# A change to a kernel

A Trainium2 kernel in raw Bass. Each change is traced through the code before it is run; then its result is given, and at the end why.

## The inputs

From the reference program:

~~~python
D_MODEL = 1024
BATCH = 1
SEQ = 512
DEPTH = 1
HEAD_DIM = 64
MOBA_HEADS = 8
MOBA_BLOCK = 256
MOBA_TOPK = 3
SWA_Q_HEADS = 8
SWA_KV_HEADS = 2
SWA_WINDOW = 128
N_REL_BUCKETS = 32
REL_MAX_DISTANCE = 2048
D_FF = 4 * D_MODEL
Q_CHUNK = 128
NORM_EPS = 1e-6
MOBA_WIDTH = MOBA_HEADS * HEAD_DIM
SWA_Q_WIDTH = SWA_Q_HEADS * HEAD_DIM
SWA_KV_WIDTH = SWA_KV_HEADS * HEAD_DIM
N_ATTN_HEADS = MOBA_HEADS + SWA_Q_HEADS
IN_WIDTH = 3 * MOBA_WIDTH + SWA_Q_WIDTH + 2 * SWA_KV_WIDTH + 2 * D_MODEL
kernel_name = "hybrid_moba_swa_gated_block"
_drawn_inputs = setup_inputs
def setup_inputs(seed: int = 0) -> dict:
    key = jax.random.key(seed)
    ks = jax.random.split(key, 20)
    f32 = jnp.float32
    nrm = lambda k, shape, s: jax.random.normal(k, shape, f32) * s
    return {
        "x": nrm(ks[0], (BATCH, SEQ, D_MODEL), 1.0),
        "rel_bias": nrm(ks[1], (N_REL_BUCKETS, N_ATTN_HEADS), 0.5),
        "g_mix": 1.0 + nrm(ks[2], (DEPTH, D_MODEL), 0.02),
        "w_in": nrm(ks[3], (DEPTH, D_MODEL, IN_WIDTH), D_MODEL ** -0.5),
        "b_gate": nrm(ks[4], (DEPTH, 2 * D_MODEL), 0.02),
        "q_norm_a": 1.0 + nrm(ks[5], (DEPTH, HEAD_DIM), 0.02),
        "k_norm_a": 1.0 + nrm(ks[6], (DEPTH, HEAD_DIM), 0.02),
        "q_norm_b": 1.0 + nrm(ks[7], (DEPTH, HEAD_DIM), 0.02),
        "k_norm_b": 1.0 + nrm(ks[8], (DEPTH, HEAD_DIM), 0.02),
        "sinks": nrm(ks[9], (DEPTH, SWA_Q_HEADS), 0.5),
        "w_branch_a": nrm(ks[10], (DEPTH, MOBA_WIDTH, D_MODEL), MOBA_WIDTH ** -0.5),
        "w_branch_b": nrm(ks[11], (DEPTH, SWA_Q_WIDTH, D_MODEL), SWA_Q_WIDTH ** -0.5),
        "w_out": nrm(ks[12], (DEPTH, D_MODEL, D_MODEL), D_MODEL ** -0.5),
        "g_ffn": 1.0 + nrm(ks[13], (DEPTH, D_MODEL), 0.02),
        "w_ff1": nrm(ks[14], (DEPTH, D_MODEL, D_FF), D_MODEL ** -0.5),
        "w_ff2": nrm(ks[15], (DEPTH, D_FF, D_MODEL), D_FF ** -0.5),
    }
def setup_inputs(seed=0):
    import zlib
    import numpy as np
    out = dict(_drawn_inputs(seed))
    spreads = {}
    factors = {'g_mix': 8.0,
     'b_gate': 8.0,
     'q_norm_a': 8.0,
     'k_norm_a': 8.0,
     'q_norm_b': 8.0,
     'k_norm_b': 8.0,
     'sinks': 29.841,
     'g_ffn': 8.669}
    for name, (base, spread) in spreads.items():
        noise = np.random.default_rng([zlib.crc32(name.encode()), seed]).standard_normal(out[name].shape)
        drawn = base * np.exp(spread * noise) if base else spread * noise
        out[name] = __import__('jax').numpy.asarray(drawn.astype(out[name].dtype))
    for name, factor in factors.items():
        out[name] = (out[name] * factor).astype(out[name].dtype)
    return out
~~~

## The kernel

This version passes the check below. Parts that the changes do not touch are left out, as marked.

~~~python
import numpy as np
import concourse.bass as bass
from concourse import mybir
from contextlib import ExitStack
D, S, HD, DFF = 1024, 512, 64, 4096
P = 128
KT = D // P
QT = S // P
NBUCKET, MAXDIST, WINDOW = 32, 2048, 128
EPS = 1e-6
MASK = -1e30
NH = 16
KV_B, V_B = 0, 5
N_QKV, N_GATE, N_BRANCH, N_OUT = 18, 16, 8, 8
G_GATE = N_QKV
G_BRANCH = G_GATE + N_GATE
G_OUT = G_BRANCH + N_BRANCH
G_FF = G_OUT + N_OUT
CHUNKS = 4
PER_CHUNK = 16
N_SLABS = G_FF + CHUNKS * PER_CHUNK
LATE = G_BRANCH + 2
LOOP_FROM = LATE + 2
RAW, WS = 4, 2
FIRST = 2
N_REST = KT // FIRST - 1
WARM_UP = 10
QKV_KIND = ["k", "q", "q", "q", "q", "v"] + ["k", "q"] * 4 + ["v"] * 4
QKV_TILE = [0, 1, 2, 3, 4, 0] + [5, 9, 6, 10, 7, 11, 8, 12] + [1, 2, 3, 4]
K_SLAB = {t: g for g, t in enumerate(QKV_TILE) if QKV_KIND[g] == "k"}
Y_B, Y_A = 1, 9
C_MIX, C_FFN, C_BGATE, C_NORM, C_SINK, N_PAR = 0, 8, 16, 32, 36, 44
T_A, T_B, N_TAB = 0, 640, 1024
P_BASE = [0, 128, 384, 768]
def norm_column(slab):
    return C_NORM + (0 if slab < V_B else 2) + (QKV_KIND[slab] == "q")
def build(nc, x_t, slabs, params, table, onehot, tab_dram, out):
    F32, R = mybir.dt.float32, mybir.dt.float32r
    ALU, ACT = mybir.AluOpType, mybir.ActivationFunctionType
    ctx = ExitStack()
    with ctx:
        def sb(name, shape, dt):
            return ctx.enter_context(nc.sbuf_tensor(name, shape, dt))
        def sem(name):
            return ctx.enter_context(nc.semaphore(name))
        w_raw = sb("w_raw", [P, RAW, D], F32)
        w_hi, w_lo = sb("w_hi", [P, WS, D], R), sb("w_lo", [P, WS, D], R)
        x_hi, x_lo = sb("x_hi", [P, KT, S], R), sb("x_lo", [P, KT, S], R)
        qk_hi, qk_lo = sb("qk_hi", [P, 13, S], R), sb("qk_lo", [P, 13, S], R)
        even, odd = qk_hi, qk_lo
# ... lines 51 to 64 left out
        bank = [ctx.enter_context(nc.psum_tensor(f"bank{i}", [P, 512], F32)) for i in range(8)]
# ... lines 66 to 76 left out
        tmp_a, tmp_b = probs[:, 0:S], probs[:, S:2 * S]
        arrived = [sem(f"slab_arrived{i}") for i in range(RAW)]
        x_arrived = [sem(f"x_arrived{i}") for i in range(KT)]
        par_arrived = sem("par_arrived")
        tab_arrived = sem("tab_arrived")
# ... lines 82 to 85 left out
        par_ready = sem("par_ready")
        w_hi_ready, w_lo_ready = sem("w_hi_ready"), sem("w_lo_ready")
        slab_done = sem("slab_done")
        acc_read = sem("acc_read")
        x_hi_ready, x_lo_ready = sem("x_hi_ready"), sem("x_lo_ready")
        xsq_ready, xsum_ready = sem("xsq_ready"), sem("xsum_ready")
        first_arrived = [sem("first_arrived0"), sem("first_arrived1")]
        first_ready = sem("first_ready")
        rest_ready = sem("rest_ready")
        ms_done, ms_ready, r_root_ready, r_ready = (sem(n) for n in ("ms_done", "ms_ready", "r_root_ready", "r_ready"))
        tab_done, tab_copied = sem("tab_done"), sem("tab_copied")
# ... lines 97 to 111 left out
        m_hi_ready, m_lo_ready = sem("m_hi_ready"), sem("m_lo_ready")
        x2_arrived = [sem(f"x2_arrived{i}") for i in range(KT)]
        x1_hi_ready, x1_lo_ready = sem("x1_hi_ready"), sem("x1_lo_ready")
        x1sq_ready, x1sum_ready = sem("x1sq_ready"), sem("x1sum_ready")
# ... lines 116 to 120 left out
        def qk_count(slab):
            return sum(kind != "v" for kind in QKV_KIND[:slab])
        def v_count(slab):
            return sum(kind == "v" for kind in QKV_KIND[:slab])
        def read(g):
            return g - N_QKV + 1
        def acc(g):
            return bank[{3: 5, 4: 6, 5: 7}.get(g, g % 3)]
        N_QK, N_V = qk_count(N_QKV), v_count(N_QKV)
        def key_tiles(i, qt):
            return QT - 1 - qt, min(2, qt + 1) if i < 8 else qt + 1
        def order(i, qt):
            return QT * i + (QT - 1 - qt)
        HALVES = [(3, 2), (1, 0)]
        EVEN, ODD = slice(0, HD), slice(HD, P)
        def k_tile(t):
            return t - 4 if t else 0
        def y_tile(i):
            return (Y_B + i // 2) if i < 8 else (Y_A + i // 2 - 4)
        def branch_banks(n):
            return (bank[2], bank[1]) if n % 2 else (bank[0], bank[3])
        def y_part(i):
            return store[0:HD, 15, :] if i < NH - 2 else bias_m[0:HD, 0, :]
        def y_rows(i):
            return slice(HD * (i % 2), HD * (i % 2) + HD)
        HALF_TOKENS = [slice(0, S // 2), slice(S // 2, S)]
        block = ctx.enter_context(nc.Block())
        @block.sync
        def _(sp):
            def load_slab(g):
                if g >= RAW:
                    if g < RAW + 2:
                        sp.wait_ge(first_ready, g - RAW + 1)
                    if g > RAW:
                        sp.wait_ge(w_lo_ready, g - RAW)
                    else:
                        sp.wait_ge(rest_ready, N_REST)
                sp.dma_start(w_raw[:, g % RAW, :], slabs[g]).then_inc(arrived[g % RAW], 16)
            def load_first(g):
                sp.dma_start(w_raw[:, g, 0:FIRST * P], slabs[g][:, 0:FIRST * P]).then_inc(first_arrived[g], 16)
            def load_rest(g):
                sp.dma_start(w_raw[:, g, FIRST * P:D], slabs[g][:, FIRST * P:D]).then_inc(arrived[g], 16)
            def load_bias(i):
                if i >= 2:
                    sp.wait_ge(max_ready, QT * (i - 1))
                else:
                    sp.wait_ge(tab_stored, 16)
                at, n = (T_B, 2 * P) if i < 8 else (T_A, S)
                src = bass.AP(tensor=tab_dram.tensor, offset=i * N_TAB + at, ap=[[1, P], [1, n]])
                sp.dma_start(bias_m[:, i % 2, 0:n], src).then_inc(bias_arrived[i % 2], 16)
            sp.dma_start(par[:, :], params).then_inc(par_arrived, 16)
            for k in range(KT):
                sp.dma_start(store[:, k, :], x_t[k]).then_inc(x_arrived[k], 16)
                if k == 0:
                    load_first(0)
                if k == 1:
                    load_rest(0)
            load_first(1)
            load_rest(1)
            sp.dma_start(hot, onehot).then_inc(tab_arrived, 16)
            sp.dma_start(tabw[0:NBUCKET, :], table).then_inc(tab_arrived, 16)
            for g in range(2, G_FF):
                if g == 14:
                    sp.wait_ge(tab_copied, 2)
                    sp.dma_start(tab_dram, tab).then_inc(tab_stored, 16)
                if g == 16:
                    load_bias(0)
                    load_bias(1)
                if 2 <= g - 22 < NH:
                    load_bias(g - 22)
                if G_BRANCH + 6 <= g < G_OUT + 6:
                    n = g - G_BRANCH - 6
                    sp.wait_ge(acc_read, read(G_BRANCH + n))
                    sp.dma_start(store[:, n, :], x_t[n]).then_inc(x2_arrived[n], 16)
                load_slab(g)
            with sp.Fori(0, CHUNKS) as c:
                for k in range(PER_CHUNK):
                    g = sp.snap(c * PER_CHUNK + (G_FF + k))
                    sp.wait_ge(w_lo_ready, c * PER_CHUNK + (G_FF + k - RAW))
                    sp.dma_start(w_raw[:, (G_FF + k) % RAW, :],
                                 slabs[bass.ds(g, 1)].rearrange("a p n -> (a p) n")
                                 ).then_inc(arrived[(G_FF + k) % RAW], 16)
            for n in range(KT - 1):
                sp.wait_ge(out_ready, n + 1)
                sp.dma_start(out[n], store[:, 8 + n, :]).then_inc(out_stored, 16)
            for h, part in enumerate(HALF_TOKENS):
                sp.wait_ge(out_ready, KT + h)
                sp.dma_start(out[KT - 1][:, part], store[:, 8 + KT - 1, part]).then_inc(out_stored, 16)
            sp.wait_ge(out_stored, 16 * (KT + 1))
        @block.gpsimd
        def _(pool):
            pool.memset(ident[:, :], 0.0).then_inc(ident_ready, 1)
            pool.wait_ge(ident_ready, 1)
            pool.affine_select(out=ident[:, :], in_=ident[:, :], compare_op=ALU.not_equal, fill=1.0,
                               base=0, pattern=[[-1, P]], channel_multiplier=1).then_inc(ident_ready, 1)
            def split_lo(g, count):
                pool.wait_ge(w_hi_ready, count)
                pool.tensor_tensor(w_lo[:, g % WS, :], w_raw[:, g % RAW, :],
                                   w_hi[:, g % WS, :].bitcast(F32), ALU.subtract).then_inc(w_lo_ready, 1)
            for g in range(2):
                pool.wait_ge(w_hi_ready, 2 * g + 2)
                for k in range(FIRST, KT, FIRST):
                    part = slice(P * k, P * (k + FIRST))
                    pool.tensor_tensor(w_lo[:, g, part], w_raw[:, g, part], w_hi[:, g, part].bitcast(F32),
                                       ALU.subtract).then_inc(w_lo_ready if g and k + FIRST == KT else rest_ready, 1)
            def qk_split_lo(g, s):
                t, n = QKV_TILE[g], qk_count(g)
                pool.wait_ge(qk_hi_ready, n + 1)
                pool.wait_ge(w_lo_ready, s)
                if QKV_KIND[g] == "q":
                    lo_even, lo_odd = even[ODD, t, :], odd[EVEN, t, :]
                else:
                    kt = k_tile(t)
                    lo_even, lo_odd = k_lo[EVEN, kt, :], k_lo[ODD, kt, :]
                pool.tensor_tensor(lo_even, pre[n % 2][EVEN, :], even[EVEN, t, :].bitcast(F32),
                                   ALU.subtract).then_inc(even_lo_ready, 1)
                pool.wait_ge(even_lo_ready, n + 1)
                pool.tensor_tensor(lo_odd, pre[n % 2][ODD, :], odd[ODD, t, :].bitcast(F32),
                                   ALU.subtract).then_inc(qk_lo_ready, 1)
                pool.wait_ge(qk_lo_ready, n + 1)
            for s in range(2, LOOP_FROM):
                if s != LATE:
                    split_lo(s, s + 3)
                g = s - 4 if s <= V_B + 3 else s - 3
                if 0 <= g < N_QKV and QKV_KIND[g] != "v":
                    qk_split_lo(g, s)
            with pool.Fori(0, (N_SLABS - LOOP_FROM) // RAW) as c:
                for k in range(RAW):
                    split_lo(LOOP_FROM + k, c * RAW + (LOOP_FROM + k + 3))
        @block.scalar
        def _(act):
            def split_hi(g, c=None):
                at = 0 if c is None else c * PER_CHUNK
                act.wait_ge(arrived[g % RAW], 16 * (g // RAW + 1) + (0 if c is None else c * (16 * PER_CHUNK // RAW)))
                if g >= WS:
                    act.wait_ge(slab_done, at + (g - WS + 1))
                act.activation(w_hi[:, g % WS, :], w_raw[:, g % RAW, :], ACT.Copy).then_inc(w_hi_ready, 1)
            def hi_part(g, part, loaded):
                act.wait_ge(loaded, 16)
                act.activation(w_hi[:, g, part], w_raw[:, g, part], ACT.Copy).then_inc(w_hi_ready, 1)
            act.preload_act_table_set("natural_log_exp_and_others")
            act.wait_ge(par_arrived, 16)
            for k in range(KT):
                if k == 1:
                    hi_part(0, slice(0, FIRST * P), first_arrived[0])
                if k == 2:
                    hi_part(0, slice(FIRST * P, D), arrived[0])
                act.wait_ge(x_arrived[k], 16)
                act.activation(x_hi[:, k, :], store[:, k, :], ACT.Copy,
                               scale=par[:, C_MIX + k:C_MIX + k + 1]).then_inc(x_hi_ready, 1)
            hi_part(1, slice(0, FIRST * P), first_arrived[1])
            hi_part(1, slice(FIRST * P, D), arrived[1])
            for k in range(KT):
                if k == 3:
                    split_hi(2)
                if k > 4:
                    act.wait_ge(xsum_ready, k - 4)
                act.activation(xsq[k % 4] if k else x_sum, store[:, k, :], ACT.Square).then_inc(xsq_ready, 1)
            def qkv_square(g):
                if QKV_KIND[g] != "v":
                    n = qk_count(g)
                    act.wait_ge(slab_done, g + 1)
                    if n:
                        act.wait_ge(sq_lo_ready, n)
                        act.wait_ge(ss_done, n)
                    act.activation(sq_hi, acc(g)[:, :], ACT.Square).then_inc(sq_ready, 1)
                    act.activation(sq, acc(g)[:, :], ACT.Square).then_inc(sq_ready, 1)
            def power(out_, square, in_, ready, count):
                act.activation(out_, in_, ACT.Ln).then_inc(ready, 1)
                act.wait_ge(ready, count - 2)
                act.activation(out_, out_, ACT.Exp, scale=-0.5).then_inc(ready, 1)
                act.wait_ge(ready, count - 1)
                act.activation(square, out_, ACT.Square).then_inc(ready, 1)
            def qkv_hi(g):
                t = QKV_TILE[g]
                if QKV_KIND[g] != "v":
                    act.wait_ge(pre_ready, qk_count(g) + 1)
                    n = qk_count(g) % 2
                    act.activation(even[EVEN, t, :], pre[n][EVEN, :], ACT.Copy)
                    act.activation(odd[ODD, t, :], pre[n][ODD, :], ACT.Copy).then_inc(qk_hi_ready, 1)
                else:
                    act.wait_ge(vt_done, v_count(g) + 1)
                    act.activation(v_parts[:, t, :, 0::2, :],
                                   bank[5][:, :].rearrange("p (t e d) -> p t e d", t=QT, e=2),
                                   ACT.Copy).then_inc(v_hi_ready, 1)
            def qkv_root(g):
                if QKV_KIND[g] != "v":
                    n = qk_count(g)
                    act.wait_ge(ss_read, n + 1)
                    if n:
                        act.wait_ge(fix_ready, 2 * n)
                    power(root, root_sq, mean_sq, root_ready, 3 * n + 3)
            for g in range(N_QKV):
                if g and QKV_KIND[g - 1] == "v":
                    qkv_hi(g - 1)
                if g == 1:
                    split_hi(3)
                if g == 2:
                    qkv_square(3)
                elif g not in (3, 4, 7):
                    qkv_square(g)
                if g in (2, 3, 5):
# ... lines 323 to 331 left out
                if g == 4:
                    act.wait_ge(ms_ready, 1)
                    power(r_root, r_root_sq, r_inv_sq, r_root_ready, 3)
                    split_hi(7)
                if g and QKV_KIND[g - 1] != "v":
                    qkv_hi(g - 1)
                if g == 6:
# ... lines 339 to 341 left out
            def exps(i, half):
                act.wait_ge(neg_ready, 2 * i + half + 1)
                for qt in HALVES[half]:
                    n = P * key_tiles(i, qt)[1]
                    s = probs[:, P_BASE[qt]:P_BASE[qt] + n]
                    act.activation(s, s, ACT.Exp, bias=neg[:, qt:qt + 1],
                                   accum_out=den[:, qt:qt + 1]).then_inc(exp_ready, 1)
                if i < 8:
                    a = HALVES[half][1]
                    act.activation(sink_e[:, a:a + 2], neg[:, a:a + 2], ACT.Exp,
                                   bias=par[:, C_SINK + i:C_SINK + i + 1]).then_inc(sink_ready, 1)
            def probs_t_hi(i, qt):
                n = order(i, qt)
                k0, nk = key_tiles(i, qt)
                act.wait_ge(pt_done, n + 1)
                act.activation(pt_hi[:, k0:k0 + nk, P * qt:P * qt + P],
                               bank[6 - n % 2][:, 0:P * nk].rearrange("p (k q) -> p k q", k=nk),
                               ACT.Copy).then_inc(pt_hi_ready, 1)
            def gate(n):
                for j in (n, 8 + n):
                    act.wait_ge(acc_read, read(G_GATE + j))
                    act.activation(store[:, j, :], store[:, j, :], ACT.Sigmoid,
                                   bias=par[:, C_BGATE + j:C_BGATE + j + 1]).then_inc(gate_ready, 1)
            def y_hi(i):
                act.wait_ge(y_sum_ready, i + 1)
                act.activation(qk_hi[:, y_tile(i), :], y_both[:, :], ACT.Copy).then_inc(y_hi_ready, 1)
            exps(0, 0)
            qkv_hi(N_QKV - 1)
            exps(0, 1)
            for i in range(NH):
# ... lines 372 to 377 left out
                probs_t_hi(i, 0)
                if i and i % 2 == 0:
                    y_hi(i - 1)
                if i + 1 < NH:
# ... lines 382 to 394 left out
            for n in range(N_OUT):
# ... lines 396 to 401 left out
                act.activation((tmp_a, tmp_b)[n % 2] if n else r_all[:, :], store[:, n, :],
                               ACT.Square).then_inc(x1sq_ready, 1)
            def up(j, c, last=False):
                g = G_FF + j
                at = c * PER_CHUNK
                act.wait_ge(slab_done, at + (g + 1))
                act.activation(tmp_a, bank[g % 2][:, :], ACT.Relu).then_inc(relu_ready, 1)
                if isinstance(c, int):
                    split_hi(g + 2 + c * PER_CHUNK)
                else:
                    split_hi(g + 2, c)
                act.wait_ge(acc_read, at + read(g))
                act.activation(x_hi[:, j, :], tmp_b, ACT.Copy).then_inc(u_hi_ready, 1)
# ... lines 415 to 418 left out
                for n in range(8):
                    split_hi(G_FF + 8 + n + 2, c)
            for j in range(8):
                up(j, CHUNKS - 1)
            for n in range(6):
                split_hi(N_SLABS - 8 + n + 2)
        @block.vector
        def _(dve):
            dve.memset(ones[:, :], 1.0 / D).then_inc(const_ready, 1)
            for a in range(2):
                for b in range(2):
                    last = dve.memset(head_ones[HD * a:HD * (a + 1), HD * b:HD * (b + 1)].bitcast(F32),
                                      1.0 / HD if a == b else 0.0)
            last.then_inc(const_ready, 1)
            dve.memset(tabw[NBUCKET:NBUCKET + 1, :], MASK).then_inc(const_ready, 1)
            dve.wait_ge(par_arrived, 16)
            for a in (1, 3):
                col = par[:, C_NORM + a:C_NORM + a + 1]
                dve.tensor_scalar(col, col, HD ** -0.5, None, ALU.mult).then_inc(par_ready, 1)
            def split_first(g):
                part = slice(0, FIRST * P)
                dve.wait_ge(w_hi_ready, 2 * g + 1)
                dve.tensor_tensor(w_lo[:, g, part], w_raw[:, g, part], w_hi[:, g, part].bitcast(F32),
                                  ALU.subtract).then_inc(first_ready, 1)
            for k in range(KT):
                if k == 1:
                    split_first(0)
                dve.wait_ge(x_hi_ready, k + 1)
                dve.scalar_tensor_tensor(out=x_lo[:, k, :], in0=store[:, k, :],
                                         scalar=par[:, C_MIX + k:C_MIX + k + 1],
                                         in1=x_hi[:, k, :].bitcast(F32), op0=ALU.mult,
                                         op1=ALU.subtract).then_inc(x_lo_ready, 1)
            split_first(1)
            for k in range(1, KT):
                dve.wait_ge(xsq_ready, k + 1)
                if k > 1:
                    dve.wait_ge(xsum_ready, k - 1)
                dve.tensor_tensor(x_sum, x_sum, xsq[k % 4], ALU.add).then_inc(xsum_ready, 1)
            def refine(out_, root_, square, x, ready, count):
                dve.scalar_tensor_tensor(out=out_, in0=square, scalar=-0.5, in1=x, op0=ALU.mult,
                                         op1=ALU.mult).then_inc(ready, 1)
                dve.wait_ge(ready, count - 1)
                dve.scalar_tensor_tensor(out=out_, in0=out_, scalar=1.5, in1=root_, op0=ALU.add,
                                         op1=ALU.mult).then_inc(ready, 1)
            def qk_split_squares(g):
                if QKV_KIND[g] != "v":
                    n = qk_count(g)
                    dve.wait_ge(sq_ready, 2 * n + 2)
                    if n:
                        dve.wait_ge(ss_done, n)
                    dve.tensor_tensor(sq_lo, sq, sq_hi.bitcast(F32), ALU.subtract).then_inc(sq_lo_ready, 1)
            def qk_mean(g):
                if QKV_KIND[g] != "v":
                    n = qk_count(g)
                    dve.wait_ge(ss_done, n + 1)
                    if n == 0:
                        dve.wait_ge(ms_done, 1)
                        dve.tensor_scalar(r_inv_sq, bank[6][:, :], EPS, None, ALU.add).then_inc(ms_ready, 1)
                        dve.wait_ge(ms_ready, 1)
                    else:
                        dve.wait_ge(fix_ready, 2 * n)
                    dve.scalar_tensor_tensor(out=mean_sq, in0=r_inv_sq, scalar=EPS, in1=bank[3 + n % 2][:, :],
                                             op0=ALU.mult, op1=ALU.add).then_inc(ss_read, 1)
            def qk_refine(g):
                if QKV_KIND[g] != "v":
                    n = qk_count(g)
                    dve.wait_ge(root_ready, 3 * n + 3)
                    if n:
                        dve.wait_ge(pre_ready, n)
                    refine(fix, root, root_sq, mean_sq, fix_ready, 2 * n + 2)
            def qk_norm(g):
                if QKV_KIND[g] != "v":
                    n = qk_count(g)
                    dve.wait_ge(fix_ready, 2 * n + 2)
                    if n >= 2:
                        dve.wait_ge(qk_lo_ready, n - 1)
                    dve.wait_ge(par_ready, 2)
                    c = norm_column(g)
                    to = pre[n % 2][:, ::-1] if QKV_KIND[g] == "k" else pre[n % 2]
                    dve.scalar_tensor_tensor(out=to, in0=acc(g)[:, :], scalar=par[:, c:c + 1],
                                             in1=fix, op0=ALU.mult, op1=ALU.mult).then_inc(pre_ready, 1)
            def v_scale(g):
                if QKV_KIND[g] == "v":
                    n = v_count(g)
                    dve.wait_ge(slab_done, g + 1)
                    dve.wait_ge(r_ready, 2)
                    if n:
                        dve.wait_ge(v_lo_ready, n)
                    dve.tensor_tensor(pre_v[:, ::-1], acc(g)[:, :], r_all[:, :], ALU.mult).then_inc(pre_v_ready, 1)
            def v_split_lo(g):
                if QKV_KIND[g] == "v":
                    t = QKV_TILE[g]
                    dve.wait_ge(v_hi_ready, v_count(g) + 1)
                    dve.tensor_tensor(v_parts[:, t, :, 1::2, :],
                                      bank[5][:, :].rearrange("p (t e d) -> p t e d", t=QT, e=2),
                                      v_parts[:, t, :, 0::2, :].bitcast(F32),
                                      ALU.subtract).then_inc(v_lo_ready, 1)
            def k_twice(t):
                dve.wait_ge(qk_hi_ready, qk_count(K_SLAB[t]) + 1)
                dve.tensor_copy(even[ODD, t, :], even[EVEN, t, :].bitcast(F32))
                dve.tensor_copy(odd[EVEN, t, :], odd[ODD, t, :].bitcast(F32)).then_inc(k_twice_ready, 1)
            for g in range(N_QKV):
                if g >= N_QKV - 4:
                    k_twice(5 + g - (N_QKV - 4))
                if g == N_QKV - 1:
                    k_twice(0)
                if g and QKV_KIND[g - 1] == "v":
                    v_split_lo(g - 1)
                v_scale(g)
# ... lines 528 to 530 left out
                qk_split_squares(g)
                if g and early:
                    qk_refine(g - 1)
                if g:
# ... lines 535 to 575 left out
            def probs_t_lo(i, qt):
                n = order(i, qt)
                k0, nk = key_tiles(i, qt)
                dve.wait_ge(pt_hi_ready, n + 1)
                dve.tensor_tensor(pt_lo[:, k0:k0 + nk, P * qt:P * qt + P],
                                  bank[6 - n % 2][:, 0:P * nk].rearrange("p (k q) -> p k q", k=nk),
                                  pt_hi[:, k0:k0 + nk, P * qt:P * qt + P].bitcast(F32),
                                  ALU.subtract).then_inc(pt_lo_ready, 1)
            def gate_scale(j):
                dve.wait_ge(slab_done, G_GATE + j + 1)
                dve.tensor_tensor(store[:, j, :], bank[j % 2][:, :], r_all[:, :],
                                  ALU.mult).then_inc(acc_read, 1)
            def y_sum(i):
                dve.wait_ge(y_part_ready, i + 1)
                if i > 1 and i % 2 == 0:
                    dve.wait_ge(y_lo_ready, i // 2)
                dve.tensor_tensor(y_both[y_rows(i), :], bank[7][0:HD, :], y_part(i), ALU.add).then_inc(y_sum_ready, 1)
            def y_lo(i):
                t = y_tile(i)
                dve.wait_ge(y_hi_ready, i // 2 + 1)
                dve.tensor_tensor(qk_lo[:, t, :], y_both[:, :], qk_hi[:, t, :].bitcast(F32),
                                  ALU.subtract).then_inc(y_lo_ready, 1)
            scores_max(0, 0)
            normalise(0, 0)
            v_split_lo(N_QKV - 1)
            scores_max(0, 1)
            normalise(0, 1)
            for i in range(NH):
# ... lines 604 to 607 left out
                if i < NH - 1:
                    gate_scale(i)
                    if i > 1 and i % 2:
                        y_lo(i - 2)
                if i:
# ... lines 613 to 624 left out
            for n in range(N_BRANCH):
                g = G_BRANCH + n
                dve.wait_ge(slab_done, g + 1)
                dve.wait_ge(gate_ready, 2 * n + 2)
                if n:
# ... lines 630 to 634 left out
                if g + 2 == LATE:
                    dve.wait_ge(w_hi_ready, LATE + 3)
                    dve.wait_ge(w_lo_ready, LATE - 1)
                    dve.tensor_tensor(w_lo[:, LATE % WS, :], w_raw[:, LATE % RAW, :],
                                      w_hi[:, LATE % WS, :].bitcast(F32), ALU.subtract).then_inc(w_lo_ready, 1)
                dve.wait_ge(part_ready, n + 1)
                dve.wait_ge(acc_read, read(g))
# ... lines 642 to 645 left out
            for n in range(N_OUT):
                g = G_OUT + n
                dve.wait_ge(slab_done, g + 1)
                dve.wait_ge(x2_arrived[n], 16)
                dve.tensor_tensor(store[:, n, :], bank[4 + n % 2][:, :], store[:, n, :],
# ... lines 651 to 663 left out
            def up(j, c):
                g = G_FF + j
                dve.wait_ge(relu_ready, c * 8 + (j + 1))
                if j:
                    dve.wait_ge(u_lo_ready, c * 8 + j)
                dve.tensor_tensor(tmp_b, tmp_a, tmp_a, ALU.mult).then_inc(acc_read, 1)
                dve.wait_ge(u_hi_ready, c * 8 + (j + 1))
                dve.tensor_tensor(x_lo[:, j, :], tmp_b, x_hi[:, j, :].bitcast(F32),
                                  ALU.subtract).then_inc(u_lo_ready, 1)
            with dve.Fori(0, CHUNKS - 1) as c:
                for j in range(8):
                    up(j, c)
                for n in range(8):
                    g = G_FF + 8 + n
                    dve.wait_ge(slab_done, c * PER_CHUNK + (g + 1))
                    dve.tensor_tensor(store[:, 8 + n, :], bank[g % 2][:, :], store[:, 8 + n, :],
                                      ALU.add).then_inc(acc_read, 1)
# ... lines 681 to 686 left out
            for n in range(8):
# ... lines 688 to 693 left out
                dve.wait_ge(rest_sum_ready, n + 1)
                for h, part in enumerate(HALF_TOKENS if n == 7 else [slice(0, S)]):
                    if n < 7 or h:
                        dve.wait_ge(slab_done, g + 1)
                    else:
                        dve.wait_ge(half_done, 1)
# ... lines 700 to 706 left out
        def _(pe):
            def products(out_, pairs, start, stop):
                last = None
                for a, (wh, wl, xh, xl) in enumerate(pairs):
                    first, end = start and a == 0, stop and a == len(pairs) - 1
                    pe.matmul(out_, wh, xh, start=first, stop=False)
                    pe.matmul(out_, wh, xl, start=False, stop=False)
                    last = pe.matmul(out_, wl, xh, start=False, stop=end)
                return last
            def weight(g, kt):
                c = slice(P * kt, P * kt + P)
                return w_hi[:, g % WS, c], w_lo[:, g % WS, c]
            def slab_part(g, acc, moving, kts, start=True, stop=True):
                return products(acc[:, :], [weight(g, kt) + moving(kt) for kt in kts], start, stop)
            def from_x(kt):
                return x_hi[:, kt, :], x_lo[:, kt, :]
            def from_qk(kt):
                return qk_hi[:, kt, :], qk_lo[:, kt, :]
            def head_norm_sum(g):
                n = qk_count(g)
                pe.wait_ge(sq_lo_ready, n + 1)
                if n >= 2:
                    pe.wait_ge(ss_read, n - 1)
                o = bank[3 + n % 2][:, :]
                pe.matmul(o, head_ones, sq_hi, start=True, stop=False)
                pe.matmul(o, head_ones, sq_lo, start=False, stop=True).then_inc(ss_done, 1)
            def v_transpose(g):
                pe.wait_ge(pre_v_ready, v_count(g) + 1)
                if v_count(g):
                    pe.wait_ge(v_lo_ready, v_count(g))
                for t in range(QT):
                    last = pe.transpose(bank[5][:, P * t:P * t + P], pre_v[:, P * t:P * t + P], ident[:, :])
                last.then_inc(vt_done, 1)
            def after(g):
                if QKV_KIND[g] == "v":
                    v_transpose(g)
                else:
                    head_norm_sum(g)
            def qkv_read(g):
                if QKV_KIND[g] == "v":
                    pe.wait_ge(pre_v_ready, v_count(g) + 1)
                else:
                    pe.wait_ge(pre_ready, qk_count(g) + 1)
            def mean_square(total, out_):
                return pe.matmul(out_[:, :], ones[:, :].to_broadcast([P, P]), total, start=True, stop=True)
            pe.wait_ge(const_ready, 1)
            for _ in range(WARM_UP):
                pe.matmul(bank[7][:, 0:P], ones[:, :].to_broadcast([P, P]), ones[:, :].to_broadcast([P, P]), start=True, stop=True)
            pe.wait_ge(const_ready, 3)
            pe.wait_ge(ident_ready, 2)
            AFTER = {2: 7, 3: 6, 4: 5, 5: 6, 6: 7, 7: 7, 8: 5, 9: 4, 10: 4, 11: 4, 12: 4, 13: 4, 14: 4}
            for g in range(N_QKV):
                if g > 1:
                    pe.wait_ge(w_lo_ready, g)
                if g > 8:
                    qkv_read(g - 3)
                elif g > 5:
                    qkv_read(g - 6)
                if g == 4:
                    pe.wait_ge(ms_ready, 1)
                for kt in range(KT):
                    if g < 2:
                        if kt < FIRST:
                            pe.wait_ge(first_ready, g + 1)
                        elif g and kt >= KT - FIRST:
                            pe.wait_ge(w_lo_ready, 1)
                        else:
                            pe.wait_ge(rest_ready, N_REST * g + kt // FIRST)
                    if g == 0:
                        pe.wait_ge(x_lo_ready, kt + 1)
                    last = slab_part(g, acc(g), from_x, [kt], kt == 0, kt == KT - 1)
                    if g == 2 and kt == 2:
                        pe.wait_ge(xsum_ready, KT - 1)
                        mean_square(x_sum, bank[6]).then_inc(ms_done, 1)
                        after(0)
                    if g == 8 and kt == 6:
                        pe.wait_ge(tab_arrived, 32)
                        qkv_read(4)
                        qkv_read(5)
                        pe.matmul(bank[7][0:NH, :], tabw, hot[:, 0:S], start=True, stop=True)
                        pe.matmul(bank[6][0:NH, :], tabw, hot[:, S:N_TAB], start=True,
                                  stop=True).then_inc(tab_done, 1)
                    if g == V_B + 1 and kt == 5:
                        qkv_read(3)
                    if g >= 2 and kt == AFTER.get(g, 3 if QKV_KIND[g - 1] != "v" else 5):
                        after(g - 1)
                last.then_inc(slab_done, 1)
            def scores(i, qt):
                n = order(i, qt)
                own, parts = (ODD, odd) if i % 2 else (EVEN, even)
                q = (1 + i // 2) if i < 8 else (Y_A + i // 2 - 4)
                k = 0 if i < 8 else 5 + i // 2 - 4
                k0, nk = key_tiles(i, qt)
                qs, ks = slice(P * qt, P * qt + P), slice(P * k0, P * (k0 + nk))
                if n >= 3:
                    pe.wait_ge(max_ready, n - 2)
                o = bank[2 + (n + 1) % 3][:, 0:P * nk]
                pe.matmul(o, parts[:, q, qs], parts[:, k, ks], start=True, stop=False)
                pe.matmul(o, parts[own, q, qs], k_lo[own, k_tile(k), ks], start=False,
                          stop=True).then_inc(scores_done, 1)
            def probs_transpose(i, qt):
                n = order(i, qt)
                pe.wait_ge(probs_ready, n + 1)
                if n >= 2:
                    pe.wait_ge(pt_lo_ready, n - 1)
                for j in range(key_tiles(i, qt)[1]):
                    at = P_BASE[qt] + P * j
                    last = pe.transpose(bank[6 - n % 2][:, P * j:P * j + P], probs[:, at:at + P], ident[:, :])
                last.then_inc(pt_done, 1)
            def values(i):
                pe.wait_ge(pt_lo_ready, QT * (i + 1))
# ... lines 818 to 821 left out
                for kt in reversed(range(QT)):
# ... lines 823 to 825 left out
                    pe.matmul(bank[7][:, q0:q1], both, pt_hi[:, kt, q0:q1], start=(kt == QT - 1), stop=False,
                              skip_group_check=True)
                    last = pe.matmul(bank[7][0:HD, q0:q1], v_parts[:, v, kt, 2 * e, :],
                                     pt_lo[:, kt, q0:q1], start=False, stop=(kt == 0), skip_group_check=True)
                last.then_inc(pv_done, 1)
            def gate_part(j, kts, stop):
                g = G_GATE + j
                if kts[0] == 0:
                    pe.wait_ge(w_lo_ready, g)
                    if j < 2:
                        qkv_read(g - 3)
                    else:
                        pe.wait_ge(acc_read, read(g - 2))
                last = slab_part(g, bank[j % 2], from_x, kts, kts[0] == 0, stop)
                if stop:
                    last.then_inc(slab_done, 1)
            pe.wait_ge(qk_lo_ready, N_QK)
            pe.wait_ge(k_twice_ready, 5)
# ... lines 844 to 848 left out
            scores(0, 0)
            after(N_QKV - 1)
            gate_part(0, [3, 4, 5, 6, 7], True)
            for i in range(NH - 1):
# ... lines 853 to 865 left out
            def branch_b(n, kts=(0, 1, 2, 3)):
                g = G_BRANCH + n
                if kts[0] == 0:
                    pe.wait_ge(w_lo_ready, g)
                    if n == 0:
                        pe.wait_ge(acc_read, read(g - 2))
                    elif n == 1:
                        pe.wait_ge(max_ready, QT * NH)
                    else:
                        pe.wait_ge(acc_read, read(g - 2))
                slab_part(g, branch_banks(n)[0], lambda kt: from_qk(Y_B + kt), kts, kts[0] == 0, kts[-1] == 3)
            def branch_a(n, kts):
                last = slab_part(G_BRANCH + n, branch_banks(n)[1], lambda kt: from_qk(Y_A + kt - 4), kts,
                                 kts[0] == 4, kts[-1] == 7)
                if kts[-1] == 7:
                    last.then_inc(slab_done, 1)
            probs_transpose(NH - 1, 3)
            probs_transpose(NH - 1, 2)
# ... lines 884 to 900 left out
            for n in range(N_OUT):
                g = G_OUT + n
                pe.wait_ge(w_lo_ready, g)
                if n >= 2:
                    pe.wait_ge(acc_read, read(g - 2))
                for kt in range(KT):
                    if n == 0:
                        pe.wait_ge(m_lo_ready, kt + 1)
                    last = slab_part(g, bank[4 + n % 2], from_x, [kt], kt == 0, kt == KT - 1)
                last.then_inc(slab_done, 1)
            def feed_forward(c, last_chunk=False):
                at = c * PER_CHUNK
                for j in range(8):
                    g = G_FF + j
                    pe.wait_ge(w_lo_ready, at + g)
                    pe.wait_ge(acc_read, at + read(g - 2))
                    for kt in range(KT):
                        if j == 0:
                            pe.wait_ge(x1_lo_ready, kt + 1)
                        last = slab_part(g, bank[g % 2], from_qk, [kt], kt == 0, kt == KT - 1)
                    last.then_inc(slab_done, 1)
                for n in range(8):
                    g = G_FF + 8 + n
                    pe.wait_ge(w_lo_ready, at + g)
                    pe.wait_ge(acc_read, at + read(g - 2))
                    if last_chunk and n == 7:
                        for part, b, done in zip(HALF_TOKENS, (g % 2, 2), (half_done, slab_done)):
                            last = products(bank[b][:, part], [weight(g, kt) + tuple(a[:, part] for a in from_x(kt))
                                                                   for kt in range(KT)], True, True)
                            last.then_inc(done, 1)
                        break
                    for kt in range(KT):
                        if n == 0:
                            pe.wait_ge(u_lo_ready, c * 8 + (kt + 1))
                        last = slab_part(g, bank[g % 2], from_x, [kt], kt == 0, kt == KT - 1)
                    last.then_inc(slab_done, 1)
            with pe.Fori(0, CHUNKS - 1) as c:
                feed_forward(c)
# ... lines 939 to 941 left out
def rel_bucket(n):
    n = np.maximum(n, 0)
    exact = NBUCKET // 2
    nf = np.maximum(n, 1).astype(np.float32)
    large = exact + (np.log(nf / np.float32(exact)) / np.float32(np.log(MAXDIST / exact))
                     * np.float32(NBUCKET - exact)).astype(np.int32)
    return np.where(n < exact, n, np.minimum(large, NBUCKET - 1))
def distance_onehot():
    hot = np.zeros((NBUCKET + 1, N_TAB), np.float32)
    for at, n, limit in ((T_A, T_B, S), (T_B, N_TAB - T_B, WINDOW)):
        d = np.arange(n) - (P - 1)
        row = np.where((d >= 0) & (d < limit), rel_bucket(d), NBUCKET)
        hot[row, at + np.arange(n)] = 1.0
    return hot
def as_slabs(w):
    n = w.shape[1] // P
    return w.reshape(KT, P, n, P).transpose(2, 1, 0, 3).reshape(n, P, D)
def kernel(**inputs):
    import concourse.bacc as bacc
# ... lines 961 to 977 left out
    def columns(v):
        return v.reshape(-1, P).T
    def twice(v):
        return np.tile(v.reshape(-1, 1), (2, 1))
    params = np.concatenate(
        [columns(a["g_mix"]), columns(a["g_ffn"]), columns(a["b_gate"]), twice(a["k_norm_b"]),
         twice(a["q_norm_b"]), twice(a["k_norm_a"]), twice(a["q_norm_a"]),
         np.tile(a["sinks"].reshape(1, 8)[:, order_b], (P, 1))], axis=1)
    table = np.concatenate([a["rel_bias"][:, 8:][:, order_b], a["rel_bias"][:, :8]], axis=1)
    arrays = {
        "x_t": a["x"].reshape(S, D).T.reshape(KT, P, S),
        "slabs": slabs, "params": params, "table": table, "onehot": distance_onehot(),
    }
# ... lines 991 to 993 left out
    aps = [nc.dram_tensor(k, v.shape, F32, kind="ExternalInput").ap() for k, v in arrays.items()]
    tab_dram = nc.dram_tensor("tab_dram", (NH, N_TAB), F32, kind="Internal").ap()
    out = nc.dram_tensor("out", (KT, P, S), F32, kind="ExternalOutput").ap()
# ... lines 997 to 1000 left out
~~~

## The check

Each version is built for the chip and then run in the instruction-level simulator with its race detector on. The run must end, and the outputs must be finite and agree with the reference within bounds. A version can fail by a data race, a semaphore race, a deadlock, NaN or inf, wrong values, a read of memory that it has not written, or a refusal by the build. The simulator fills memory that was never written with NaN and refuses most reads of bytes that still belong to an earlier tile.

## Change 1, to the kernel above

~~~diff
--- before.py
+++ after.py
@@ -173,10 +173,10 @@
                 sp.dma_start(store[:, k, :], x_t[k]).then_inc(x_arrived[k], 16)
                 if k == 0:
                     load_first(0)
+                    load_first(1)
                 if k == 1:
                     load_rest(0)
-            load_first(1)
-            load_rest(1)
+                    load_rest(1)
             sp.dma_start(hot, onehot).then_inc(tab_arrived, 16)
             sp.dma_start(tabw[0:NBUCKET, :], table).then_inc(tab_arrived, 16)
             for g in range(2, G_FF):
@@ -217,9 +217,9 @@
                 pool.wait_ge(w_hi_ready, count)
                 pool.tensor_tensor(w_lo[:, g % WS, :], w_raw[:, g % RAW, :],
                                    w_hi[:, g % WS, :].bitcast(F32), ALU.subtract).then_inc(w_lo_ready, 1)
-            for g in range(2):
-                pool.wait_ge(w_hi_ready, 2 * g + 2)
-                for k in range(FIRST, KT, FIRST):
+            for k in range(FIRST, KT, FIRST):
+                for g in range(2):
+                    pool.wait_ge(w_hi_ready, g + 3)
                     part = slice(P * k, P * (k + FIRST))
                     pool.tensor_tensor(w_lo[:, g, part], w_raw[:, g, part], w_hi[:, g, part].bitcast(F32),
                                        ALU.subtract).then_inc(w_lo_ready if g and k + FIRST == KT else rest_ready, 1)
@@ -263,13 +263,13 @@
             for k in range(KT):
                 if k == 1:
                     hi_part(0, slice(0, FIRST * P), first_arrived[0])
+                    hi_part(1, slice(0, FIRST * P), first_arrived[1])
                 if k == 2:
                     hi_part(0, slice(FIRST * P, D), arrived[0])
+                    hi_part(1, slice(FIRST * P, D), arrived[1])
                 act.wait_ge(x_arrived[k], 16)
                 act.activation(x_hi[:, k, :], store[:, k, :], ACT.Copy,
                                scale=par[:, C_MIX + k:C_MIX + k + 1]).then_inc(x_hi_ready, 1)
-            hi_part(1, slice(0, FIRST * P), first_arrived[1])
-            hi_part(1, slice(FIRST * P, D), arrived[1])
             for k in range(KT):
                 if k == 3:
                     split_hi(2)
@@ -437,18 +437,18 @@
                 dve.tensor_scalar(col, col, HD ** -0.5, None, ALU.mult).then_inc(par_ready, 1)
             def split_first(g):
                 part = slice(0, FIRST * P)
-                dve.wait_ge(w_hi_ready, 2 * g + 1)
+                dve.wait_ge(w_hi_ready, g + 1)
                 dve.tensor_tensor(w_lo[:, g, part], w_raw[:, g, part], w_hi[:, g, part].bitcast(F32),
                                   ALU.subtract).then_inc(first_ready, 1)
             for k in range(KT):
                 if k == 1:
                     split_first(0)
+                    split_first(1)
                 dve.wait_ge(x_hi_ready, k + 1)
                 dve.scalar_tensor_tensor(out=x_lo[:, k, :], in0=store[:, k, :],
                                          scalar=par[:, C_MIX + k:C_MIX + k + 1],
                                          in1=x_hi[:, k, :].bitcast(F32), op0=ALU.mult,
                                          op1=ALU.subtract).then_inc(x_lo_ready, 1)
-            split_first(1)
             for k in range(1, KT):
                 dve.wait_ge(xsq_ready, k + 1)
                 if k > 1:
@@ -754,10 +754,22 @@
                 pe.matmul(bank[7][:, 0:P], ones[:, :].to_broadcast([P, P]), ones[:, :].to_broadcast([P, P]), start=True, stop=True)
             pe.wait_ge(const_ready, 3)
             pe.wait_ge(ident_ready, 2)
-            AFTER = {2: 7, 3: 6, 4: 5, 5: 6, 6: 7, 7: 7, 8: 5, 9: 4, 10: 4, 11: 4, 12: 4, 13: 4, 14: 4}
-            for g in range(N_QKV):
-                if g > 1:
-                    pe.wait_ge(w_lo_ready, g)
+            for kt in range(KT):
+                pe.wait_ge(x_lo_ready, kt + 1)
+                for g in range(2):
+                    if kt < FIRST:
+                        pe.wait_ge(first_ready, g + 1)
+                    elif g and kt >= KT - FIRST:
+                        pe.wait_ge(w_lo_ready, 1)
+                    else:
+                        pe.wait_ge(rest_ready, 2 * (kt // FIRST) - 1 + g)
+                    last = slab_part(g, acc(g), from_x, [kt], kt == 0, kt == KT - 1)
+                    if kt == KT - 1:
+                        last.then_inc(slab_done, 1)
+            AFTER = {4: {3: 2, 7: 3}, 5: {6: 4}}
+            AFTER_KT = {5: 6, 6: 7, 7: 7, 8: 5, 9: 4, 10: 4, 11: 4, 12: 4, 13: 4, 14: 4}
+            for g in range(2, N_QKV):
+                pe.wait_ge(w_lo_ready, g)
                 if g > 8:
                     qkv_read(g - 3)
                 elif g > 5:
@@ -765,20 +777,15 @@
                 if g == 4:
                     pe.wait_ge(ms_ready, 1)
                 for kt in range(KT):
-                    if g < 2:
-                        if kt < FIRST:
-                            pe.wait_ge(first_ready, g + 1)
-                        elif g and kt >= KT - FIRST:
-                            pe.wait_ge(w_lo_ready, 1)
-                        else:
-                            pe.wait_ge(rest_ready, N_REST * g + kt // FIRST)
-                    if g == 0:
-                        pe.wait_ge(x_lo_ready, kt + 1)
                     last = slab_part(g, acc(g), from_x, [kt], kt == 0, kt == KT - 1)
-                    if g == 2 and kt == 2:
+                    if g == 3 and kt == 0:
                         pe.wait_ge(xsum_ready, KT - 1)
                         mean_square(x_sum, bank[6]).then_inc(ms_done, 1)
                         after(0)
+                    if g == 3 and kt == 6:
+                        after(1)
+                    if kt in AFTER.get(g, {}):
+                        after(AFTER[g][kt])
                     if g == 8 and kt == 6:
                         pe.wait_ge(tab_arrived, 32)
                         qkv_read(4)
@@ -788,7 +795,7 @@
                                   stop=True).then_inc(tab_done, 1)
                     if g == V_B + 1 and kt == 5:
                         qkv_read(3)
-                    if g >= 2 and kt == AFTER.get(g, 3 if QKV_KIND[g - 1] != "v" else 5):
+                    if g > 5 and kt == AFTER_KT.get(g, 3 if QKV_KIND[g - 1] != "v" else 5):
                         after(g - 1)
                 last.then_inc(slab_done, 1)
             def scores(i, qt):
~~~

### Trace

1. The diff, in order.
 - sync: `load_first(1)` moves behind `load_first(0)` at k=0, and `load_rest(1)` behind `load_rest(0)` at k=1. Touches `w_raw` slots 0 and 1, `first_arrived`, `arrived`.
 - gpsimd: the loops over `g` and `k` swap, and the wait becomes `w_hi_ready >= g + 3`. Touches `w_lo`, `rest_ready`, `w_lo_ready`.
 - scalar: `hi_part(1, ...)` moves into k=1 and k=2. Touches `w_hi`, `w_hi_ready`.
 - vector: `split_first(1)` moves into k=1, and the wait becomes `g + 1`. Touches `first_ready`.
 - tensor: slabs 0 and 1 interleave in banks 0 and 1, with new `rest_ready` counts.
 - tensor: `after(0)` moves to g=3 kt=0, `after(1)` to g=3 kt=6, `after(2)` and `after(3)` to g=4 kt=3 and kt=7. `after(4)` stays at g=5 kt=6.

2. Sync queue. The order is now par, x0, first0, first1, x1, rest0, rest1, x2 to x7, hot, table, slabs 2 and 3. None of these waits. Slab 0 goes to columns 0:256 and 256:1024 of slot 0, slab 1 likewise to slot 1, so the destinations are disjoint. Each half has its own semaphore reaching 16, so no in-flight pair of halves shares a count.

3. Scalar counts. At k=1, `hi_part` raises `w_hi_ready` to 1 (slab 0 first) and 2 (slab 1 first). At k=2 it becomes 3 (slab 0 rest) and 4 (slab 1 rest). Can the earlier placement wait on something not yet issued? The DMAs wait for nothing, so no. `split_hi(2)` still makes 5, which `split_lo(2, 5)` expects.

4. Vector. `split_first(0)` waits for 1 and `split_first(1)` for 2, matching step 3. `first_ready` becomes 1 for slab 0 and 2 for slab 1. Both run before x_lo for k=1, and scalar does not wait on vector in that stretch, so no cycle appears.

5. Gpsimd. FIRST=2, so k takes 2, 4, 6. The wait `g + 3` is 3 for slab 0 and 4 for slab 1, exactly the completed rest halves. The increments run:
 - k=2, g=0: `rest_ready` 1; k=2, g=1: 2
 - k=4, g=0: 3; k=4, g=1: 4
 - k=6, g=0: 5; k=6, g=1: `w_lo_ready` 1
 Formerly slab 0 gave 1, 2, 3 and slab 1 gave 4, 5. The meaning of `rest_ready == 3` has changed: it used to mean "all of slab 0", and now means "slab 0 up to column 768".

6. Tensor waits against those counts. kt 0 and 1 use `first_ready` 1 and 2. kt 2 and 3: `2 * 1 - 1 + g` gives 1 and 2. kt 4 and 5 give 3 and 4. kt 6 and 7: slab 0 waits for 5, slab 1 for `w_lo_ready` 1. All match step 5. Slab 0 accumulates in bank 0 and slab 1 in bank 1, each opened by one `start` at kt=0. The Trainium skill's PSUM page says a group's opening clear covers its own 2 KiB bank, so the interleaved groups do not clear each other's bits. `slab_done` becomes 1, then 2, in slab order.

7. Who else waits on `rest_ready`? `load_slab` on sync, which the diff does not alter:
 `if g > RAW: sp.wait_ge(w_lo_ready, g - RAW)` and `else: sp.wait_ge(rest_ready, N_REST)`.
 `N_REST = KT // FIRST - 1` = 3. For g=4 the waits are `first_ready >= 1` and `rest_ready >= 3`. Then `sp.dma_start(w_raw[:, g % RAW, :], slabs[g])` writes all 1024 columns of slot 0.

8. At `rest_ready` = 3 gpsimd has finished slab 0 at k=4. Two instructions later it runs `pool.tensor_tensor(w_lo[:, 0, 768:1024], w_raw[:, 0, 768:1024], ...)`, which makes `rest_ready` 5. Does anything hold the slab 4 DMA behind that read? Earlier on sync are only waitless DMAs, then `first_ready >= 1`, raised by vector before any of this. Scalar's copies of slab 0 are covered, since gpsimd waited for `w_hi_ready` 3; vector's read is covered by `first_ready` 1. The gpsimd read at k=6 is covered by nothing. The DMA write of columns 768:1024 is unordered with it.

9. Could the sync queue's own position order it? Issue order on the DMA queue says nothing about gpsimd, and DMAs do not wait on the compute engine without a semaphore. So the overlap stands, even if the other queued transfers usually delay slab 4. If the DMA did win, `w_lo` would take slab 4's values minus slab 0's high part.

10. Slab 5 into slot 1: `first_ready >= 2` and `w_lo_ready >= 1`. That latter increment is slab 1's k=6, the last gpsimd read of slot 1, and it follows k=2 and k=4. Each core works on its own partitions in order, and the increment means completion on all. This slot is safe.

11. The moved norm sums. At g=3 kt=0, tensor waits for `xsum_ready` 7 and `sq_lo_ready` 1. Reaching it needs `w_lo_ready` 3, from `split_hi(3)`, which waits for `slab_done` 2 and precedes `qkv_square(1)` on scalar. `after(0)` then gives `ss_done` 1, releasing that square, and `after(1)` follows at kt=6. `ms_ready` 1 for g=4 needs `ms_done` and `ss_done` 1, both given in g=3. Bank 6 is thus read before slab 4 uses it.

12. `after(2)` now sits at g=4 kt=3, behind `w_lo_ready` 4. Scalar's `qkv_square(3)` at g=2 needs `ss_done` 3, hence slab 4's high part split earlier. The place of `split_hi(4)` and `qkv_square(2)` is in the left-out scalar lines, so a deadlock there can be neither shown nor excluded. `after(3)` at g=4 kt=7 gives `ss_done` 4 before slab 5, whose banks 3 and 4 are guarded by `ss_read`.

13. Weighing. The printed counts settle one fault: sync releases slab 4's overwrite of `w_raw` slot 0 at `rest_ready` 3, though the last slab 0 read completes at 5. It lies early in the run and no line orders it. The possible deadlock around slab 4 depends on unseen lines and would come later. The race detector is expected to report the write of slab 4 against gpsimd's read: a data race.

Verdict before the run: it fails with a data race (chance of passing: 6 in 100).

### Result

The version failed with a data race.

~~~text
RaceCondition: Single-core race (core 0)
WRITE(w_raw) without proper synchronization with prior op READ(w_raw) which is Pool instruction #12, but this WRITE is only synchronized with Pool instructions through #10. The current op is SDMA packets on HWDGE queue of SP (qSPDynamicHW) engines 0,1,2,3,4,5,6,7,8,9,10,11,12,13,14,15 (#17 on engine 0).
Prior Instruction I-393 :  PL TensorTensor wait:S[w_hi_ready]>=3 out=[dt.float32r@w_lo_set+768:[[2048, 128], [1, 256]]] in=[dt.float32@w_raw_set+768:[[4096, 128], [1, 256]], dt.float32@w_hi_set+768:[[2048, 128], [1, 256]]] op=AluOpType.subtract  update:S[rest_ready]++1
Current Instruction I-71 :  SP DMACopy wait:S[rest_ready]>=3 out=[dt.float32@w_raw_set:[[4096, 128], [1, 1024]]] in=[dt.float32@slabs_set+524288:[[1024, 128], [1, 1024]]] queue=qSPDynamicHW mode=Copy oob_is_err=True cce_op=AluOpType.bypass single_packet=False ant_dge_precooked=True  update:S[slab_arrived0]+=16
~~~

## Trying a fix

Steps 7 and 8 found this fault. The message's Pool instruction #12 is the slab 0 subtraction at column 768, while the SP DMACopy waits for `rest_ready` 3, covering Pool through #10. The repair must supply count 5, `2 * N_REST - 1`; the new interleaving can stay.

~~~diff
--- before.py
+++ after.py
@@ -155,5 +155,5 @@
                         sp.wait_ge(w_lo_ready, g - RAW)
                     else:
-                        sp.wait_ge(rest_ready, N_REST)
+                        sp.wait_ge(rest_ready, 2 * N_REST - 1)
                 sp.dma_start(w_raw[:, g % RAW, :], slabs[g]).then_inc(arrived[g % RAW], 16)
             def load_first(g):
~~~

Count 5 follows the subtraction at column 768, so every gpsimd read of slot 0 precedes slab 4's write. Five increments of `rest_ready` exist and none of them depends on slab 4, so this wait cannot deadlock. The remaining risk is `after(2)` behind `w_lo_ready` 4: it needs `split_hi(4)` ahead of `qkv_square(3)` on scalar. The visible order makes that likely, though the lines are left out. Chance of passing: 85 in 100.

The patched version passed the check.

The patch cures the fault: the wait now names the last `gpsimd` read of slot 0, and the run passed, though the patched version was not run on a chip. It gives up only the overlap of slab 4's load with the two `gpsimd` subtractions that raise `rest_ready` from 3 to 5: slab 1's at column 512 and that read. The forecast's remark on `split_hi(4)` guessed at left-out scalar lines. With the printed waits, the pass shows that this call comes ahead of `qkv_square(3)`, since the reverse order would deadlock, but not on which line it stands.

## Why change 1 failed

The code alone decides the case: a wait's threshold must reach the increment of the last reader that nothing else orders before the write. Before the change, `for g in range(2)` was the outer loop, so slab 0's three increments came first and `N_REST` covered all `gpsimd` reads of slot 0. A chip has no other ordering here either; how often the load would land first was not measured.

The trace in hindsight. Steps 5, 7 and 8 decided it, and their counts hold. Step 8's "raised by vector before any of this" is not enforced, because `gpsimd` never waits on `first_ready`; slab 4's load waits on both counts, so nothing turns on it. Step 12 says "slab 5, whose banks 3 and 4 are guarded by `ss_read`"; `acc(5)` is bank 7, and banks 3 and 4 hold the norm sums of `head_norm_sum`. Step 12's possible deadlock around `after(2)` rested on left-out scalar lines. The patched version keeps the placements at g=3 and g=4 and passed, so that doubt is settled in the simulator. The slot 1 wait of step 10 is unchanged there too.

To carry over. When a change reorders the increments of a counting semaphore, recount every wait on it, including those on queues the diff leaves alone, and check that each threshold is reached only after the last access that the wait must cover and that nothing else orders.
